# A change to a kernel

A Trainium2 kernel in raw Bass. Each change is traced through the code before it is run; then its result is given, and at the end why.

## The inputs

From the reference program:

~~~python
D_MODEL = 1024
BATCH = 1
SEQ = 512
DEPTH = 2
N_MIXERS = 2
N_POOL_LAYERS = (DEPTH + N_MIXERS - 1) // N_MIXERS
N_MLA_LAYERS = DEPTH // N_MIXERS
EXPAND = 2
POOL_WIDTH = EXPAND * D_MODEL
POOL_WINDOWS = (2, 4, 8, 16)
N_POOL_GROUPS = len(POOL_WINDOWS)
POOL_GROUP = POOL_WIDTH // N_POOL_GROUPS
N_HEADS = 16
QK_NOPE_DIM = 128
QK_ROPE_DIM = 64
QK_HEAD_DIM = QK_NOPE_DIM + QK_ROPE_DIM
V_HEAD_DIM = 128
Q_LORA_RANK = 384
KV_LORA_RANK = 256
MLA_WIDTH = N_HEADS * V_HEAD_DIM
MLA_IN_WIDTH = Q_LORA_RANK + KV_LORA_RANK + QK_ROPE_DIM + MLA_WIDTH
ROPE_THETA = 10000.0
Q_BLOCK = 128
EPS = 1e-6
DEPTH_2 = 1
ATT_PATTERNS = ((128, 1), (512, 4), (2048, 16))
ATT_GROUPS = len(ATT_PATTERNS)
ATT_HEADS = 8
ATT_HEAD_DIM = 64
ATT_WIDTH = ATT_HEADS * ATT_HEAD_DIM
ATT_BLOCK = 128
RWKV_WIDTH = D_MODEL
RWKV_HEAD_DIM = 64
RWKV_HEADS = RWKV_WIDTH // RWKV_HEAD_DIM
DECAY_LORA = 64
AAA_LORA = 64
GATE_LORA = 160
D_FF = 2816
CONV_WIDTH = 3
N_BRANCHES = 2
RMS_EPS = 1e-6
def setup_inputs(seed=0):
    out = dict(first_inputs(seed))
    for name, value in second_inputs(seed + 1).items():
        if name != "x":
            out[name + "_2"] = value
    return out
def setup_inputs(seed=0):
    import zlib
    import numpy as np
    out = dict(_drawn_inputs(seed))
    spreads = {}
    factors = {'pool_norm': 3.812,
     'pool_scale': 6.007,
     'mla_norm': 8.0,
     'mla_q_norm': 8.0,
     'mla_kv_norm': 8.0,
     'b_ada_2': 2.833,
     'norm1_w_2': 6.232,
     'b_gate_2': 8.0,
     'w2_2': 173.986,
     'a0_2': 8.0,
     'k_k_2': 200.0,
     'k_a_2': 8.0,
     'lnx_w_2': 200.0,
     'lnx_b_2': 200.0,
     'norm2_w_2': 29.568,
     'conv_b_2': 64.0,
     'w0_2': 7.651,
     'w_att_out_2': 2.76}
    for name, (base, spread) in spreads.items():
        noise = np.random.default_rng([zlib.crc32(name.encode()), seed]).standard_normal(out[name].shape)
        drawn = base * np.exp(spread * noise) if base else spread * noise
        out[name] = __import__('jax').numpy.asarray(drawn.astype(out[name].dtype))
    for name, factor in factors.items():
        out[name] = (out[name] * factor).astype(out[name].dtype)
    return out
~~~

## The kernel

This version passes the check below. Parts that the changes do not touch are left out, as marked.

~~~python
from contextlib import ExitStack, nullcontext
import numpy as np
import concourse.bass as bass
from concourse import mybir
P = 128
S = 512
D = 1024
DT = D // P
EPS = 1e-6
POOL_WINDOWS = (2, 4, 8, 16)
PAD = 16
HEADS = 16
# ... lines 13 to 21 left out
CH = 64
CHUNKS = S // CH
PAIRS = D // P
RWKV_IN = 3 * D + 64 + 64 + 160
GATE0 = ATT_IN + RWKV_IN
GN_EPS = 64e-5
D_FF = 2816
# ... lines 29 to 34 stand in the diff
TWO_PI = (6.28125, 0.00193500518798828125, 3.0199159795074593e-07)
PI_IN = 3.14159250259399414
F32 = mybir.dt.float32
F32R = mybir.dt.float32r
# ... lines 39 to 52 left out
VEC_ALL = sum(r for _, r in VEC_ROWS)
VEC_TILES = -(-VEC_ALL // P)
STREAM = [("pool", 4, 6), ("pool_out", 2, 4), ("lat", 1, 4), ("mz", 1, 2), ("heads", 1, 26), ("mla_out", 2, 2),
          ("att", 3, 6), ("lora", 1, 2), ("rkv", PAIRS, 3), ("mix", 4, 2), ("wo", 2, 2), ("up", 11, 2),
          ("down", 2, 6)]
STRIP0 = {}
for _name, _n, _m in STREAM:
    STRIP0[_name] = sum(n * m for _, n, m in STREAM[:len(STRIP0)])
# ... lines 61 to 112 left out
        before = sum(2 if k % m != 1 else 1 for k in range(n + 1) if (k - n) % 2 == 0)
        return (STRIP0[ph] // 2 + before) * 16
    before = STRIP0[ph] // 2 + j // 2 + 1
# ... lines 116 to 139 left out
LEVELS = (
# ... lines 141 to 167 left out
def build(nc, a, out):
    with ExitStack() as ctx:
        def sb(name, shape, dt=F32, stack=None):
            return (stack or ctx).enter_context(nc.sbuf_tensor(name, shape, dt))
        sems = {}
        def sem(name):
            if name not in sems:
                sems[name] = ctx.enter_context(nc.semaphore(name))
            return sems[name]
        bank = [ctx.enter_context(nc.psum_tensor(f"bank{b}", [P, S], F32)) for b in range(8)]
# ... lines 178 to 188 left out
        sq = sb("sq", [P, 2 * S])
# ... lines 190 to 205 left out
        key_floor, key_rise = spare[:, 12:13], spare[:, 13:14]
# ... lines 207 to 210 left out
        gneps_c = sb("gneps_c", [P, 1])
# ... lines 212 to 214 left out
        def tile(buf, i):
            return buf[:, i * S:(i + 1) * S]
# ... lines 217 to 260 left out
        with ExitStack() as st:
# ... lines 262 to 276 left out
            with ExitStack() as st2:
                yr = sb("yr", [P, PAIRS * S], F32, st2)
                with ExitStack() as st3:
                    wlow = sb("wlow", [P, S], F32, st3)
                    glow = sb("glow", [P, 2 * S], F32, st3)
                    lw2 = sb("lw2", [P, P], F32, st3)
                    lg2 = sb("lg2", [P, 2 * P], F32, st3)
                    mid = sb("mid", [P, CHUNKS], F32, st3)
                    fade = [sb(f"fade{b}", [P, CHUNKS], F32, st3) for b in range(2)]
                    pcol = [sb(f"pcol{b}", [P, 16], F32, st3) for b in range(3)]
                    aT = [sb(f"aT{b}", [P, S], F32, st3) for b in range(2)]
                    rT = [sb(f"rT{b}", [P, S], F32, st3) for b in range(2)]
                    bonus = [sb(f"bonus{b}", [P, S], F32, st3) for b in range(2)]
                    vT = [sb(f"vT{b}", [P, S], F32, st3) for b in range(2)]
                    vtok = sb("vtok", [P, S], F32, st3)
                    bN = [sb("bN", [P, S], F32, st3), tile(xT, 4)]
                    kN = sb("kN", [P, S], F32, st3)
                    bT = sb("bT", [P, S], F32, st3)
                    kkT = sb("kkT", [P, S], F32, st3)
                    Gak = sb("Gak", [P, S], F32, st3)
                    Gqb = [sb("Gqb", [P, S], F32, st3), tile(xT, 5)]
                    Gqk = sb("Gqk", [P, S], F32, st3)
                    rhs = sb("rhs", [P, CH], F32, st3)
# ... lines 300 to 306 stand in the diff
                    lwd = sb("lwd", [P, S], F32, st3)
                    restart = sb("restart", [P, S], F32, st3)
                    inv_D = sb("inv_D", [P, S], F32, st3)
                    inv_DA = sb("inv_DA", [P, S], F32, st3)
                    inv_U = sb("inv_U", [P, S], F32, st3)
                    inv_E16 = sb("inv_E16", [P, S], F32, st3)
                    inv_E32 = sb("inv_E32", [P, S], F32, st3)
                    glowL = sb("glowL", [P, S], F32R, st3)
                    lw2L = sb("lw2L", [P, P], F32R, st3)
                    lg2L = sb("lg2L", [P, 2 * P], F32R, st3)
                    aa = inv
# ... lines 318 to 320 left out
                    gn_x, gn_y, gn_sq, gn_dev = inv_DA, inv_U, inv_E16, inv_E32
# ... lines 322 to 342 left out
        V, A, G, M = nc.vector, nc.scalar, nc.gpsimd, nc.tensor
        products_done, raw_split = sem("products_done"), sem("raw_split")
        raw_loaded = [sem(f"raw_loaded{b}") for b in range(2)]
        evac = [sem(f"bank_taken{b}") for b in range(4)]
# ... lines 347 to 349 left out
        fill = lambda ph, b: FILL0[ph][b]
        def out_tile_taken(ph, t):
            b = (t // 2 % 2) * 2 + t % 2
            return evac[b], fill(ph, b) + t // 4 + 1
        def lora_loads(p):
            return ((lw2[0:64, :], a["w2_2"][0, :, p * P:(p + 1) * P]),
                    (lw2[64:128, :], a["a2_2"][0, :, p * P:(p + 1) * P]))
        def gate_bank(p):
            return bank[6 if p < PAIRS - 1 else 2]
        def gate_dst(p, j):
# ... lines 360 to 365 stand in the diff
            return (whi3, wlo3) if i % 2 else (whi[1], wlo[1])
        def mix_gate(i, j, half):
            if i % 2 == 0:
                return tile((sq, hf)[j], half)
# ... lines 370 to 386 left out
        LAT = ((0, 256), (256, 256), (512, 128), (640, 64))
# ... lines 388 to 448 left out
        def _(sp):
# ... lines 450 to 455 left out
            for ph, n, m in STREAM:
# ... lines 457 to 464 left out
                def load_strips(i):
                    for j in range(m):
                        s = STRIP0[ph] + i * m + j
                        par = s % 2 if ph == "rkv" else j % 2
# ... lines 469 to 471 left out
                        if src is None:
                            for t in range(2):
                                c0 = (GATE0 if j == 2 else ATT_IN) + t * D + i * P
                                sp.dma_start(dst[:, :, t * P:(t + 1) * P], w_in2[:, :, c0:c0 + P])\
                                    .then_inc(raw_loaded[par], 16)
                            continue
                        sp.dma_start(dst, src).then_inc(raw_loaded[par], 16)
# ... lines 479 to 504 left out
        def _(pool):
# ... lines 506 to 547 left out
            def split_ready(i, j):
                if i == 0 or (i, j) == (1, 1):
                    pool.wait_ge(products_done, done_value(STRIP0["mix"] - 1, 1))
                if i == 1 and j == 1:
                    pool.wait_ge(sem("rk.bon"), PAIRS)
# ... lines 553 to 557 left out
            def split_tile(hi, lo, x, signal):
                G.tensor_scalar(hi, x, 1.0, 1.0, ALU.mult, ALU.mult)
                pool.drain()
                G.tensor_tensor(lo, x, f32(hi), ALU.subtract).then_inc(sem(signal), 1)
# ... lines 562 to 592 left out
            def split_strips(ph, n, m, i):
                    for j in range(m):
                        s = STRIP0[ph] + i * m + j
                        par = s % 2 if ph == "rkv" else j % 2
                        _, K, W = strip_source(ph, i, j)
                        pool.wait_ge(raw_loaded[par], loaded_value(ph, i, j, m))
# ... lines 599 to 614 left out
                        else:
                            mid = first_half(K) * W
                            parts = [[x[:, c] for x in (r, h, l)] for c in (slice(0, mid), slice(mid, K * W))]
                        for r_, h_, l_ in parts:
                            G.tensor_scalar(h_, r_, 1.0, 1.0, ALU.mult, ALU.mult)
                            pool.drain()
                            G.tensor_tensor(l_, r_, f32(h_), ALU.subtract).then_inc(raw_split, 1)
# ... lines 622 to 657 left out
        def act_rms(act, name, width, src=None):
            if src is None:
                act.wait_ge(sem("norm.sum"), NORM0[name]["sum"] + 1)
            A.activation(rms4[:, :], bank[7][:, 0:4] if src is None else src, ACT.Sqrt, scale=1.0 / width, bias=eps_c[:, 0:1]).then_inc(sem("norm.rms"), 1)
# ... lines 662 to 679 left out
            pe.wait_ge(sem("norm.sq"), NORM0[name]["sq"] + n)
# ... lines 681 to 705 left out
        def add_squares(dve, name, d, which=None):
            dve.wait_ge(sem("norm.sq"), NORM0[name]["sq"] + (d if which is None else 2 * d + which) + 1)
            acc, x = (tile(hf, 0) if which else inv[:, :]), tile(sq, d % 2 if which is None else which)
            dve.drain()
            add = V.tensor_tensor(acc, acc, x, ALU.add) if d else V.tensor_copy(acc, x)
            add.then_inc(sem("norm.acc"), 1)
        def dve_inverse(dve, name):
            dve.wait_ge(sem("norm.rms"), NORM0[name]["rms"] + 1)
            V.reciprocal(rinv4[:, :], rms4[:, :]).then_inc(sem("norm.inv"), 1)
# ... lines 715 to 747 left out
        def _(pe):
# ... lines 749 to 765 left out
            def bank_free(ph, b, n):
                if isinstance(n, int) and fill(ph, b) + n == 0:
                    return
                pe.wait_ge(evac[b], fill(ph, b) + n)
# ... lines 770 to 883 left out
            for j in range(2, 4):
                s, par, w = STRIP0["lat"] + j, j % 2, LAT[j][1]
                bank_free("lat", par * 2, 1)
                product(bank[par * 2][0:w, :], par, w, 0, w, h_out, half_at=1, strip=s).then_inc(products_done, 1)
# ... lines 888 to 981 left out
            def attention(i):
                def scores(qb):
                    w = (qb + 1) * P
                    if qb > 0:
                        pe.wait_ge(sem("m.exp"), i * 8 + 2 * qb)
# ... lines 987 to 995 left out
                def turned(u):
                    qb, h = divmod(u, 2)
                    U = i * 8 + u
# ... lines 999 to 1076 left out
            for g in range(3):
# ... lines 1078 to 1090 left out
                def scores(u):
                    U = units_before + u
                    if U >= 4:
                        pe.wait_ge(sem("att.exp"), U - 2)
# ... lines 1095 to 1136 left out
                def values_taken(banks):
                    for b in banks:
                        pe.wait_ge(evac[b], fill("att", b) + 3 * g + 3)
                def turned(u):
                    U = units_before + u
                    pe.wait_ge(sem("att.exp"), U + 1)
# ... lines 1143 to 1206 left out
            def rkv_slice(p, odd, n):
                z, k = divmod(n, DT)
                z = (1, 0, 2)[z]
                s, W, c0 = STRIP0["rkv"] + p * 3 + z // 2, (256, 256, P)[z], z % 2 * P
                slot = (odd + z // 2) % 2
                if k == 0:
                    bank_free("rkv", z, p)
# ... lines 1214 to 1230 left out
            def lora_products(q):
                pe.wait_ge(sem("lw.ld"), (q + 1) * 32)
                if q == 0:
                    pe.wait_ge(sem("lora.act"), 1)
# ... lines 1235 to 1241 stand in the diff
                pe.wait_ge(sem("lw.split"), q + 1)
                pe.wait_ge(sem("wlow.split"), 1)
                for n, (w, x) in enumerate(((lw2H, wlowH), (lw2H, wlowL), (lw2L, wlowH))):
                    for rows, dst in ((slice(0, 64), lora_bank(q)), (slice(64, 128), bank[7])):
                        mm = M.matmul(dst[:, :], w[rows, :], x[rows, :], start=(n == 0), stop=(n == 2))
                mm.then_inc(sem("rk.lora"), 1)
            def key_norms(q):
# ... lines 1249 to 1255 stand in the diff
            def bonus_sums(q):
                pe.wait_ge(sem("rk.bon"), q + 1)
                if q >= 2:
                    pe.wait_ge(sem("gt.taken"), 2 * q + 2)
                M.matmul(bank[6][:, :], same[64][:, :], Rr[:, :], start=True, stop=True)\
                    .then_inc(sem("rk.bs"), 1)
            def variances(p):
                pe.wait_ge(sem("gn.q"), p + 1)
                M.matmul(bank[4][:, :], same[64][:, :], gn_sq[:, :], start=True, stop=True).then_inc(sem("gn.v"), 1)
            def gate(p, bonus_taken):
                pe.wait_ge(sem("lg.ld"), (p + 1) * 64)
                pe.wait_ge(sem("rk.bonus"), bonus_taken)
                pe.wait_ge(sem("rk.y"), p + 1)
                dst = gate_bank(p)
# ... lines 1270 to 1276 left out
            def wide_part(q):
                def rkv(lo, hi):
# ... lines 1279 to 1281 left out
                rkv(0, 2)
# ... lines 1283 to 1290 left out
                rkv(8, 16)
                if q >= 2:
                    key_norms(q)
                rkv(16, 20)
# ... lines 1295 to 1298 left out
                rkv(20, 24)
                if q == 1:
                    key_norms(1)
            def gates(q):
                pe.wait_ge(evac[0], fill("rkv", 0) + q + 1)
                for n in range(3 * DT):
                    gate_part(q, n)
                pe.wait_ge(sem("rk.bonus"), q)
# ... lines 1307 to 1309 left out
            def mix_part(kind, i, half, k, n):
                K, dst = (4 if kind == "a" else PAIRS), bank[MIX_BANK[kind][i % 2][half]]
                if n == 0 and k == 0:
                    if i >= 2:
                        pe.wait_ge(sem("mx.att_taken" if kind == "a" else "mx.r_taken"), 2 * (i - 2) + half + 1)
                    elif (kind, i, half) == ("r", 0, 1):
# ... lines 1316 to 1321 stand in the diff
                    strip_ready(STRIP0["mix"] + 2 * i + (kind == "r"), int(k > 0))
                if n == 0 and half == 0 and i == 0:
                    if kind == "a":
                        pe.wait_ge(sem("mx.at"), k + 1)
# ... lines 1326 to 1357 left out
            def chunk_products(dst, left, right, lo=0, hi=CHUNKS, start=None):
                for c in range(lo, hi):
                    cs = slice(c * CH, (c + 1) * CH)
                    for rows in HEAD_ROWS:
                        R = right[rows, 0:CH] if right is identity or right is centre else right[rows, cs]
# ... lines 1363 to 1365 left out
            def gram(q, name):
                b, left, right = {"D": (1, bT, aT[q % 2]), "A": (0, aT[q % 2], bT), "ak": (7, kkT, aT[q % 2]),
                                  "qb": (0, bT, rT[q % 2]), "qk": (7, kkT, rT[q % 2])}[name]
                if name == "D":
                    pe.wait_ge(sem("rk.kr"), q + 1)
                    pe.wait_ge(evac[1], fill("rkv", 1) + min(q + 1 + (q == 0), PAIRS))
                elif name == "A":
# ... lines 1373 to 1379 stand in the diff
                    pe.wait_ge(sem("rk.te"), q * 3 + 2)
                chunk_products(bank[b], left, right).then_inc(sem("rk.gram"), 1)
            def turn(b, x, signal, by=identity):
                chunk_products(bank[b], x, by).then_inc(sem(signal), 1)
            def level(q, k, w):
                left, right, _ = LEVELS[k][w]
                if k == 0 and w == 0:
                    pe.wait_ge(sem("rk.ge"), q * 8 + GRAM_TAKEN["DA"])
                elif k == 0:
                    pe.wait_ge(sem("rk.bonus"), min(q + (q == 0), PAIRS))
# ... lines 1390 to 1396 left out
                               identity if right == "I" else inv_t[right]).then_inc(sem(f"inv.pe{w}"), 1)
# ... lines 1398 to 1443 left out
            def started(b, left, right, hi=CHUNKS):
                return chunk_products(bank[b], left, right, 0, hi, start=0)
            def chain(p):
                par = p % 2
# ... lines 1448 to 1455 left out
                    else:
                        beside_last_chain(2 * step)
                        beside_last_chain(2 * step + 1)
                pe.wait_ge(sem("rk.ge"), p * 8 + GRAM_TAKEN["qk"])
# ... lines 1460 to 1474 stand in the diff
                        pe.wait_ge(sem("sq.st"), p * (CHUNKS - 1) + c)
                        each_head(bank[2][:, cs], aT[par][:, cs], state, False).then_inc(sem("sq.r"), 1)
                        each_head(bank[3][:, cs], state, rT[par][:, cs], False)
                    between(c * 3)
                    pe.wait_ge(sem("sq.re"), p * CHUNKS + c + 1)
                    each_head(bank[5][:, cs], inverse[par][:, cs], rhs, True).then_inc(sem("sq.sa"), 1)
                    between(c * 3 + 1)
                    pe.wait_ge(sem("sq.se"), p * CHUNKS + c + 1)
                    if c + 1 < CHUNKS:
                        mm = each_head(bank[4][:, cs], bN[par][:, cs], sa, False)
# ... lines 1485 to 1489 left out
                    mm = each_head(bank[3][:, cs], sa, Gqb[par][:, cs], False)
                    if c + 1 == CHUNKS:
# ... lines 1492 to 1502 left out
            pe.wait_ge(evac[0], fill("rkv", 0) + 1)
# ... lines 1504 to 1507 left out
            for step in range(1, 24):
                prepare(0, step)
                for n in range(*GATES_BESIDE.get(step, (0, 0))):
# ... lines 1511 to 1517 stand in the diff
                if p + 2 < PAIRS:
                    wide_part(p + 2)
                    gates(p + 2)
# ... lines 1521 to 1586 left out
            pe.wait_ge(sem("norm.sq"), n0["sq"] + DT)
# ... lines 1588 to 1590 left out
        def _(act):
# ... lines 1592 to 1610 left out
            for g in range(4):
                s0 = STRIP0["pool"] + 6 * g
                for t in range(4):
# ... lines 1614 to 1617 left out
                    A.copy(upad[n % 2][:, PAD:PAD + S], bank[t][:, :]).then_inc(evac[t], 1)
# ... lines 1619 to 1629 left out
            A.activation(tile(ang, 1), tile(ang, 0), ACT.Sin, scale=0.5).then_inc(sem("trig.s"), 1)
            def take_latent(t):
                s, half, b = ((0, 0, 0), (0, 1, 1), (1, 0, 2), (1, 1, 3), (2, 1, 0))[t]
                product_ready(STRIP0["lat"] + s, half)
                A.copy(lat_t[t], bank[b][:, :]).then_inc(evac[b], 1)
# ... lines 1635 to 1638 left out
            A.activation(tile(hf, 0), lat_t[3], ACT.Square).then_inc(sem("norm.sq"), 1)
            take_latent(4)
            act.drain()
            A.activation(tile(hf, 1), lat_t[4], ACT.Square).then_inc(sem("norm.sq"), 1)
# ... lines 1643 to 1657 left out
            def take_queries(i):
                head_products("q", i, 0)
                for h in range(2):
                    b = HEAD_USE[f"q{h}", i][0]
                    A.copy(tile(qT, h), bank[b][:, :]).then_inc(evac[b], 1)
            def take_keys(i):
                head_products("kv", i, 0)
                for h in range(2):
                    b = HEAD_USE[f"k{h}", i][0]
                    A.activation(tile(kT, h), bank[b][:, :], ACT.Copy, scale=QK_SCALE).then_inc(evac[b], 1)
            def take_values(i):
# ... lines 1669 to 1671 left out
                for n, name in enumerate(("va", "vb")):
                    b = HEAD_USE[name, i][0]
                    A.copy(vN[:, n * 512:(n + 1) * 512], bank[b][:, :]).then_inc(evac[b], 1)
            def take_condition(i):
                b = HEAD_USE["ada", i][0]
                act.wait_ge(sem("ada.col"), i + 1)
                A.copy(ada[:, i * 6:(i + 1) * 6], bank[b][:, 0:6]).then_inc(evac[b], 1)
            def upper_part(t):
                act.wait_ge(sem("m.y"), t // 2 * 4 + 4)
                A.copy(y2H[:, t * S:(t + 1) * S], tile(zm, t)).then_inc(sem("m.hi"), 1)
            def attention(i):
                def exponentials(u):
# ... lines 1684 to 1687 left out
                    A.activation(prob[n][:, 0:w], score_bank[u % 2][:, 0:w], ACT.Exp, bias=stat[:, n:n + 1],
                                 accum_out=stat[:, 4 + n:5 + n]).then_inc(sem("m.exp"), 1)
                def take_turned(u):
# ... lines 1691 to 1694 left out
                    A.copy(probT[u % 2][:, 0:w], turn_bank[:, 0:w]).then_inc(sem("m.te"), 1)
# ... lines 1696 to 1764 left out
            for g in range(3):
# ... lines 1766 to 1776 left out
                def exponentials(u):
                    h, blocks = units[u]
                    U = units_before + u
# ... lines 1780 to 1782 left out
                    for qb, kb0, nk, c0 in att_rows(blocks):
                        n = g * 32 + qb * ATT_HEADS + h
                        ex = A.activation(ap_[U % 2][:, c0:c0 + nk * P], bank[score_slot(U)][:, c0:c0 + nk * P],
                                          ACT.Exp, bias=nmax[:, n:n + 1], accum_out=den[:, n:n + 1])
                    ex.then_inc(sem("att.exp"), 1)
                exponentials(0)
                exponentials(1)
                for b in range(4):
                    product_ready(sg + 5, b // 2)
                    A.copy(tile(av, b), bank[b][:, :]).then_inc(evac[b], 1)
                def take_pair(u):
                    h = units[u][0]
                    act.wait_ge(sem("att.pv"), units_before + u + 1)
                    A.copy(tile(num[g], h // 2), bank[7][:, :]).then_inc(sem("att.num"), 1)
# ... lines 1797 to 1804 left out
            act.wait_ge(sem("att.exp"), units_before)
# ... lines 1806 to 1818 left out
            A.activation(fac[:, :], fac[:, :], ACT.Exp).then_inc(sem("st.e"), 1)
# ... lines 1820 to 1830 left out
                    act.dma_start(dst, src).then_inc(sem("lw.ld"), 16)
            def sigmoids(q):
                act.wait_ge(sem("rk.lora"), q + 1)
                if q > 0:
# ... lines 1835 to 1842 stand in the diff
                for g in range(3):
                    f = (fac0 if g == 0 else fac[:, 32 * g:32 * g + 32])[:, :]
                    f = f.rearrange("p (k h) -> p k h", k=4)[:, :, 2 * pr:2 * pr + 2]
                    A.copy(spread[g][:, :].rearrange("p (k h e) -> p k h e", k=4, h=2),
                           f.unsqueeze(3).to_broadcast([P, 4, 2, 64])).then_inc(sem("cmb.f"), 1)
                if pr == 0:
                    act.wait_ge(evac[2], fill("lora", 2) + 1)
                    A.activation(wlow[0:64, :], wlow[0:64, :], ACT.Tanh).then_inc(sem("lora.act"), 1)
                if pr == 1:
                    for b in (0, 3):
                        act.wait_ge(evac[b], fill("lora", b) + 1)
                    A.activation(tile(glow, 0), tile(glow, 0), ACT.Sigmoid)
                    for r0 in (64, 32):
                        A.activation(glow[r0:r0 + 32, S:2 * S], glow[0:32, S:2 * S], ACT.Sigmoid)
                    A.activation(glow[0:32, S:2 * S], glow[0:32, S:2 * S], ACT.Sigmoid).then_inc(sem("lora.act"), 1)
# ... lines 1858 to 1866 left out
            def load_mix_gates(i):
                act.wait_ge(sem("gt.kept"), 16 * (2 * i + 2))
                if i < 2:
                    act.wait_ge(sem("rk.bon"), PAIRS)
# ... lines 1871 to 1877 left out
            def mix_gates(i):
                act.wait_ge(sem(f"mx.gates{i % 2}"), i // 2 * 64 + 64)
                for j in range(2):
                    for half in range(2):
                        g = mix_gate(i, j, half)
# ... lines 1883 to 1905 stand in the diff
                A.activation(out_[:, :], bank[z][:, :], ACT.Copy, scale=pcol[q % 3][:, 11 + z:12 + z])\
                    .then_inc(sem(f"rk.first{z}"), 1)
            def wide_part(q):
                more = q < PAIRS
# ... lines 1910 to 1918 left out
                if more:
                    act.wait_ge(sem("rk.bon"), q)
                    first_term(q, 1, Kr)
# ... lines 1922 to 1925 left out
                if more:
                    act.wait_ge(sem("rk.bs"), q)
                    first_term(q, 0, Rr)
                    key_lengths(q)
                    act.wait_ge(sem("rk.bonus"), q - 1)
                    act.wait_ge(sem("rk.tv"), q - 1)
                    first_term(q, 2, vT[q % 2])
            def take_gate(q, turn):
# ... lines 1934 to 1940 left out
                A.copy(tile(xT, q % 2 * 2 + j), gate_dst(q, j)[:, :]).then_inc(sem("gt.taken"), 1)
# ... lines 1942 to 1944 left out
            def chain(p):
                def take_right_side(c):
                    act.wait_ge(sem("sq.r"), p * CHUNKS + c + 1)
                    A.copy(rhs[:, :], bank[2][:, c * CH:(c + 1) * CH]).then_inc(sem("sq.re"), 1)
                for c in range(CHUNKS):
                    cs = slice(c * CH, (c + 1) * CH)
                    take_right_side(c)
                    act.wait_ge(sem("sq.sa"), p * CHUNKS + c + 1)
                    A.copy(sa[:, :], bank[5][:, cs]).then_inc(sem("sq.se"), 1)
                    if c + 1 < CHUNKS:
                        act.wait_ge(sem("sq.s"), p * (CHUNKS - 1) + c + 1)
# ... lines 1956 to 1959 left out
                A.activation(gn_y[:, :], bank[3][:, :], ACT.Copy, scale=SCAN_SCALE ** -2).then_inc(sem("gn.y"), 1)
                A.activation(gn_sq[:, :], bank[3][:, :], ACT.Square, scale=SCAN_SCALE ** -2).then_inc(sem("gn.q"), 1)
# ... lines 1962 to 1966 left out
            act.wait_ge(sem("rk.bon"), 1)
# ... lines 1968 to 1994 left out
            with act.Fori(0, 11) as i:
                s0 = STRIP0["up"] + i * 2
                for t in range(4):
# ... lines 1998 to 2000 left out
                    A.activation(tile(sq if t < 2 else hf, t % 2), bank[t][:, :], ACT.Identity,
                                 scale=dcol("conv_w_2", n + 4 * FT), bias=dcol("conv_b_2", n))\
                        .then_inc(sem("up.tap"), 1)
                    if t >= 2:
                        act.wait_ge(evac[t - 2], fill("up", t - 2) + i + 1)
# ... lines 2006 to 2010 left out
            for d in range(DT - 1):
# ... lines 2012 to 2014 left out
                A.activation(tile(sq, d % 2), xt[d], ACT.Square).then_inc(sem("norm.sq"), 1)
# ... lines 2016 to 2025 left out
            for t in (1, 3):
                y = ytok[:, t * D:(t + 1) * D]
                A.activation(y, y, ACT.Copy, scale=rinv4[:, t:t + 1]).then_inc(sem("fin.act"), 1)
        @block.vector
        def _(dve):
# ... lines 2031 to 2111 left out
            def residual(ph, strips, last, name, gate=None, squares=(None,)):
                for t in range(DT):
                    product_ready(STRIP0[ph] + t // 4 * 2 * strips + t // 2 % 2 * strips + last, t % 2)
                    b = t // 2 % 2 * 2 + t % 2
                    add = V.tensor_tensor(xt[t], bank[b][:, :], xt[t], ALU.add) if gate is None else \
                        V.scalar_tensor_tensor(xt[t], bank[b][:, :], ada[:, gate + t:gate + t + 1], xt[t],
                                               ALU.mult, ALU.add)
                    add.then_inc(evac[b], 1)
# ... lines 2120 to 2156 left out
            V.reciprocal(over_rms4("n_kv")[:, :], ms4[:, :]).then_inc(sem("norm.inv"), 1)
# ... lines 2158 to 2170 left out
            def take_ropes(i):
# ... lines 2172 to 2176 left out
                V.tensor_tensor(qrope[:, :], tile(sq, 0), tile(sq, 1), ALU.add).then_inc(sem("qrope"), 1)
            def lower_part(t):
                dve.wait_ge(sem("m.hi"), t + 1)
                V.tensor_tensor(tile(y2L, t), tile(zm, t), f32(y2H[:, t * S:(t + 1) * S]),
                                ALU.subtract).then_inc(sem("m.lo"), 1)
            def attention(i):
# ... lines 2183 to 2200 left out
                def divide(u):
                    w, n = (u // 2 + 1) * P, u % 4
                    dve.wait_ge(sem("m.exp"), i * 8 + u + 1)
# ... lines 2204 to 2283 left out
            def take_out(g):
                for j in range(2):
                    product_ready(HEAD_S["o", g], j)
                    b = HEAD_USE[f"o{j}", g][0]
                    V.tensor_tensor(xt[2 * g + j], bank[b][:, :], xt[2 * g + j], ALU.add).then_inc(evac[b], 1)
# ... lines 2289 to 2324 left out
            for g in range(3):
                units = att_units(g)
                def maxima(u):
                    h, blocks = units[u]
                    U = units_before + u
# ... lines 2330 to 2332 left out
                    for run in runs:
                        qb, _, nk, c0 = run[0]
# ... lines 2335 to 2340 left out
                def take_turned(u):
                    U = units_before + u
# ... lines 2343 to 2387 left out
            def by_chunk(x):
                return x.rearrange("p (c t) -> p c t", c=CHUNKS)
            def masked(dst, x, name):
                m = chunk_mask[name][:, :].unsqueeze(1).to_broadcast([P, CHUNKS, CH])
                return V.tensor_tensor(by_chunk(dst[:, :]), by_chunk(x[:, :]), m, ALU.mult)
            def columns_of(q):
                pc = pcol[q % 3]
                V.tensor_copy(pc[:, 0:3], vec[:, mu:mu + 24].rearrange("p (j r) -> p j r", j=3)[:, :, q:q + 1])
                w0 = VEC0["w0_2"]
                V.tensor_copy(pc[:, 3:10], vec[:, w0:w0 + 56].rearrange("p (j r) -> p j r", j=7)[:, :, q:q + 1])
                V.tensor_copy(pc[:, 10:11], one_minus_ka[:, q:q + 1])
                V.tensor_copy(pc[:, 11:14], one_minus_mu[:, 0:24].rearrange("p (j r) -> p j r", j=3)[:, :, q:q + 1])
                dve.drain()
                V.memset(pc[:, 14:15], 0.0).then_inc(sem("rk.pc"), 1)
            def take_product(q, z, out_):
                pc = pcol[q % 3]
                product_ready(STRIP0["rkv"] + q * 3 + z // 2, (1, 0, 1)[z])
                if q >= 1:
                    dve.wait_ge(sem(f"rk.first{z}"), q)
                    V.scalar_tensor_tensor(out_[:, 1:S], bank[z][:, 0:S - 1], pc[:, z:z + 1], out_[:, 1:S],
                                           ALU.mult, ALU.add).then_inc(evac[z], 1)
                else:
                    shifted(bank[z], pc[:, z:z + 1], pc[:, 11 + z:12 + z], out_[:, :]).then_inc(evac[z], 1)
# ... lines 2411 to 2467 stand in the diff
                dve.drain()
            def wide_part(q):
                more = q < PAIRS
                if q >= 2:
                    dve.wait_ge(sem("gn.y"), q - 1)
# ... lines 2473 to 2480 left out
                if more:
                    take_product(q, 0, Rr)
# ... lines 2483 to 2486 left out
            def prepared(q):
# ... lines 2488 to 2494 left out
                def take_level(k):
                    for w, (_, _, to) in enumerate(LEVELS[k]):
# ... lines 2497 to 2534 left out
            def combine(pr):
# ... lines 2536 to 2543 left out
                V.tensor_tensor(tile(at, pr).rearrange("p (q b) -> p b q", b=4), n_[1].rearrange("p (b q) -> p b q", b=4),
                                n_[0].rearrange("p (q b) -> p b q", b=4), ALU.add).then_inc(sem("att.at"), 1)
# ... lines 2546 to 2579 left out
            for i in range(4):
                for half in range(2):
                    g = mix_gate(i, 0, half)
                    dve.wait_ge(sem("mx.sig"), i * 4 + half + 1)
# ... lines 2584 to 2586 left out
                for half in range(2):
                    y, g = mix_gate(i, 0, half), mix_gate(i, 1, half)
                    dve.wait_ge(sem("mx.sig"), i * 4 + half + 3)
# ... lines 2590 to 2603 left out
            with dve.Fori(0, 11) as i:
                for t in range(4):
# ... lines 2606 to 2611 left out
                    V.scalar_tensor_tensor(acc[:, 2:S], u[:, 0:S - 2], dcol("conv_w_2", n), acc[:, 2:S],
                                           ALU.mult, ALU.add).then_inc(evac[t], 1)
# ... lines 2614 to 2625 left out
            for t in range(DT):
                product_ready(STRIP0["down"] + t // 4 * 6 + t // 2 % 2 * 3 + 2, t % 2)
                b = t // 2 % 2 * 2 + t % 2
                V.scalar_tensor_tensor(xt[t], bank[b][:, :], ada[:, 5 * DT + t:5 * DT + t + 1], xt[t],
                                       ALU.mult, ALU.add).then_inc(evac[b], 1)
# ... lines 2631 to 2663 left out
~~~

## The check

Each version is built for the chip and then run in the instruction-level simulator with its race detector on. The run must end, and the outputs must be finite and agree with the reference within bounds. A version can fail by a data race, a semaphore race, a deadlock, NaN or inf, wrong values, a read of memory that it has not written, or a refusal by the build. The simulator fills memory that was never written with NaN and refuses most reads of bytes that still belong to an earlier tile.

## Change 1, to the kernel above

~~~diff
--- before.py
+++ after.py
@@ -29,6 +29,7 @@
 FT = D_FF // P
 DOWN_K = (8, 8, 6)
 SCAN_SCALE = 2.0 ** -20
+DECAY_RATE = float(np.exp(-0.5))
 KEY_MIN = 1e-12
 BIG = 1e30
 ROUND = 1.5 * 2.0 ** 23
@@ -300,7 +301,7 @@
                     sa = sb("sa", [P, CH], F32, st3)
                     state = sb("state", [P, CH], F32, st3)
                     cc = sb("cc", [P, S], F32, st3)
-                    kk = sb("kk", [P, S], F32, st3)
+                    sb("beside_keys", [P, S], F32, st3)
                     epos = sb("epos", [P, S], F32, st3)
                     Rr = sb("Rr", [P, S], F32, st3)
                     Kr = sb("Kr", [P, S], F32, st3)
@@ -360,6 +361,10 @@
             return bank[GATE_BANK[min(p, 2)][j]]
         def lora_bank(q):
             return bank[5 if q else 3]
+        def deviation_tile(p):
+            return bank[4] if p < PAIRS - 1 else gn_dev
+        def decay_tiles(q):
+            return (bank[5], bank[7], bank[7]) if q else (lwd, cc, epos)
         def mix_slot(kind, i):
             if kind == "a":
                 return whi[0], wlo[0]
@@ -1235,7 +1240,7 @@
                     pe.wait_ge(evac[3], fill("lora", 3) + 1)
                     pe.wait_ge(sem("att.num"), 12)
                 else:
-                    pe.wait_ge(sem("rk.sig"), q)
+                    pe.wait_ge(sem("rk.kr"), q)
                 if q == 1:
                     pe.wait_ge(sem("cmb.used"), 4)
                     pe.wait_ge(sem("gt.taken"), 1)
@@ -1249,7 +1254,9 @@
                 pe.wait_ge(sem("rk.sq"), q + 1)
                 if q == 0:
                     pe.wait_ge(sem("rk.sig"), 1)
-                elif q >= 2:
+                else:
+                    pe.wait_ge(sem("rk.bon"), q)
+                if q >= 2:
                     pe.wait_ge(sem("gn.q"), q - 1)
                 M.matmul(bank[3][:, :], same[64][:, :], tile(sq, 0), start=True, stop=True)\
                     .then_inc(sem("rk.ss"), 1)
@@ -1316,6 +1323,7 @@
                         pe.wait_ge(sem("rk.y"), PAIRS)
                     elif (kind, i, half) == ("r", 1, 0):
                         pe.wait_ge(sem("gn.s"), PAIRS)
+                        pe.wait_ge(sem("rk.y"), PAIRS)
                     elif (kind, i, half) == ("r", 1, 1):
                         pe.wait_ge(sem("rk.y"), PAIRS + 1)
                 if n == 0 and half == 0 and k in (0, first_half(K)):
@@ -1373,7 +1381,7 @@
                     pe.wait_ge(sem("gt.taken"), 2 * q + 2)
                     pe.wait_ge(evac[0], fill("rkv", 0) + min(q + 1 + (q == 0), PAIRS))
                 elif name == "ak":
-                    pe.wait_ge(sem("rk.sig"), min(q + 1 + (q == 0), PAIRS))
+                    pe.wait_ge(sem("rk.ex" if q == 0 else "rk.kr"), min(q + 1 + (q == 0), PAIRS))
                 elif name == "qb":
                     pe.wait_ge(sem("rk.ge"), q * 8 + GRAM_TAKEN["E32"])
                 elif name == "qk":
@@ -1460,15 +1468,15 @@
                 pe.wait_ge(sem("rk.te"), p * 3 + 3)
                 pe.wait_ge(evac[2], fill("rkv", 2) + min(p + 2, PAIRS))
                 started(2, Gak, vtok).then_inc(sem("sq.r"), 1)
-                pe.wait_ge(sem("rk.nr"), min(p + 2, PAIRS))
-                started(3, vtok, Gqk)
                 if p >= 1:
-                    pe.wait_ge(sem("gn.s"), p)
+                    pe.wait_ge(sem("rk.y"), p + 1)
                 else:
                     pe.wait_ge(sem("gt.taken"), 4)
                 started(4, kN, vtok, hi=CHUNKS - 1)
+                pe.wait_ge(sem("rk.bon"), min(p + 2, PAIRS))
+                started(3, vtok, Gqk)
                 pe.wait_ge(sem("inv.dve"), (p + 1) * TAKEN_ALL)
-                pe.wait_ge(sem("rk.sig"), min(p + 2, PAIRS))
+                pe.wait_ge(sem("rk.ex"), min(p + 2, PAIRS))
                 for c in range(CHUNKS):
                     cs = slice(c * CH, (c + 1) * CH)
                     if c > 0:
@@ -1511,7 +1519,7 @@
                     if n == 0:
                         pe.wait_ge(sem("cmb.used"), 4)
                     if n == 3 * DT:
-                        pe.wait_ge(sem("rk.sig"), 2)
+                        pe.wait_ge(sem("rk.ex"), 2)
                     gate_part(1, n)
             for p in range(PAIRS):
                 chain(p)
@@ -1835,8 +1843,11 @@
                     act.wait_ge(sem("rk.kr"), q)
                 pc = pcol[q % 3]
                 act.wait_ge(sem("rk.pc"), q + 1)
-                A.activation(lwd[:, :], lora_bank(q)[:, :], ACT.Sigmoid, bias=pc[:, 3:4])
+                A.activation(decay_tiles(q)[0][:, :], lora_bank(q)[:, :], ACT.Sigmoid, bias=pc[:, 3:4])
                 A.activation(aa[:, :], bank[7][:, :], ACT.Sigmoid, bias=pc[:, 4:5]).then_inc(sem("rk.sig"), 1)
+                if q:
+                    act.drain()
+                    A.copy(lwd[:, :], decay_tiles(q)[0][:, :]).then_inc(sem("rk.rate"), 1)
             for pr in range(4):
                 if pr >= 1:
                     act.wait_ge(sem("cmb.pe"), pr)
@@ -1883,23 +1894,30 @@
                         A.activation(g, g, ACT.Sigmoid, bias=col("b_gate_2", j * DT + i * 2 + half))\
                             .then_inc(sem("mx.sig"), 1)
             def key_squares(q):
-                act.wait_ge(sem("rk.kk"), q + 1)
-                A.activation(tile(sq, 0), kk[:, :], ACT.Square).then_inc(sem("rk.sq"), 1)
+                act.wait_ge(sem("rk.pc"), q + 1)
+                act.wait_ge(evac[1], fill("rkv", 1) + q + 1)
+                A.activation(tile(sq, 0), Kr[:, :], ACT.Square, scale=pcol[q % 3][:, 5:6]).then_inc(sem("rk.sq"), 1)
             def key_lengths(q):
                 act.wait_ge(sem("rk.ss"), q + 1)
-                A.activation(tile(sq, 1), bank[3][:, :], ACT.Relu, bias=key_floor)
+                A.activation(bank[3][:, :], bank[3][:, :], ACT.Relu, bias=key_floor)
                 act.drain()
-                A.activation(tile(sq, 1), tile(sq, 1), ACT.Sqrt, bias=key_rise).then_inc(sem("rk.nr"), 1)
+                A.activation(bank[3][:, :], bank[3][:, :], ACT.Sqrt, bias=key_rise).then_inc(sem("rk.nr"), 1)
             def decays(q):
+                _, sums, grown = decay_tiles(q)
                 act.wait_ge(sem("rk.lp"), q + 1)
-                A.activation(epos[:, :], cc[:, :], ACT.Exp)
-                A.activation(fade[q % 2][:, 0:CHUNKS - 1], fade[q % 2][:, 0:CHUNKS - 1], ACT.Exp)
-                A.activation(lwd[:, :], lwd[:, :], ACT.Exp)
-                act.drain()
-                A.activation(cc[:, :], cc[:, :], ACT.Exp, scale=-1.0).then_inc(sem("rk.ex"), 1)
+                A.activation(lwd[:, :], lwd[:, :], ACT.Exp, scale=-DECAY_RATE)
+                A.activation(fade[q % 2][:, 0:CHUNKS - 1], fade[q % 2][:, 0:CHUNKS - 1], ACT.Exp, scale=-DECAY_RATE)
+                if q:
+                    A.activation(cc[:, :], sums[:, :], ACT.Exp, scale=DECAY_RATE)
+                    act.drain()
+                    A.activation(grown[:, :], sums[:, :], ACT.Exp, scale=-DECAY_RATE).then_inc(sem("rk.ex"), 1)
+                else:
+                    A.activation(grown[:, :], sums[:, :], ACT.Exp, scale=-DECAY_RATE)
+                    act.drain()
+                    A.activation(cc[:, :], sums[:, :], ACT.Exp, scale=DECAY_RATE).then_inc(sem("rk.ex"), 1)
             def deviations(p):
                 act.wait_ge(sem("gn.v"), p + 1)
-                A.activation(gn_dev[:, :], bank[4][:, :], ACT.Sqrt, scale=1.0 / 64, bias=gneps_c[:, 0:1])\
+                A.activation(deviation_tile(p)[:, :], bank[4][:, :], ACT.Sqrt, scale=1.0 / 64, bias=gneps_c[:, 0:1])\
                     .then_inc(sem("gn.s"), 1)
             def first_term(q, z, out_):
                 product_ready(STRIP0["rkv"] + q * 3 + z // 2, (1, 0, 1)[z])
@@ -2411,57 +2429,61 @@
                 dve.drain()
             def take_key(q):
                 take_product(q, 1, Kr)
-                V.tensor_scalar(kk[:, :], Kr[:, :], pcol[q % 3][:, 5:6], None, ALU.mult).then_inc(sem("rk.kk"), 1)
             def log_decays(q):
+                rates, sums, _ = decay_tiles(q)
                 dve.wait_ge(sem("rk.sig"), q + 1)
-                V.tensor_scalar(lwd[:, :], lwd[:, :], -float(np.exp(-0.5)), None, ALU.mult)
-                dve.drain()
-                V.tensor_tensor_scan(cc[:, :], restart[:, :], lwd[:, :], 0.0, ALU.mult, ALU.add)
-                dve.drain()
-                V.tensor_copy(mid[:, :], cc[:, CH // 2 - 1:S:CH])
-                dve.drain()
-                V.tensor_tensor(by_chunk(cc[:, :]), by_chunk(cc[:, :]),
+                V.tensor_tensor_scan(sums[:, :], restart[:, :], rates[:, :], 0.0, ALU.mult, ALU.add)
+                dve.drain()
+                V.tensor_copy(mid[:, :], sums[:, CH // 2 - 1:S:CH])
+                dve.drain()
+                V.tensor_tensor(by_chunk(sums[:, :]), by_chunk(sums[:, :]),
                                 mid[:, :].unsqueeze(2).to_broadcast([P, CHUNKS, CH]), ALU.subtract)
                 dve.drain()
-                V.tensor_tensor(fade[q % 2][:, 0:CHUNKS - 1], cc[:, CH - 1:S - CH:CH], mid[:, 1:CHUNKS], ALU.add)
-                V.tensor_tensor(lwd[:, :], cc[:, :], lwd[:, :], ALU.subtract).then_inc(sem("rk.lp"), 1)
+                V.tensor_tensor(fade[q % 2][:, 0:CHUNKS - 1], sums[:, CH - 1:S - CH:CH], mid[:, 1:CHUNKS], ALU.add)
+                if q:
+                    dve.wait_ge(sem("rk.rate"), q)
+                V.tensor_tensor(lwd[:, :], sums[:, :], lwd[:, :], ALU.subtract).then_inc(sem("rk.lp"), 1)
             def key_directions(q):
+                lengths = bank[3]
                 dve.wait_ge(sem("rk.nr"), q + 1)
-                V.reciprocal(tile(sq, 1), tile(sq, 1))
-                dve.drain()
-                V.tensor_tensor(kk[:, :], kk[:, :], tile(sq, 1), ALU.mult)
+                V.reciprocal(lengths[:, :], lengths[:, :])
+                dve.drain()
+                V.scalar_tensor_tensor(lengths[:, :], Kr[:, :], pcol[q % 3][:, 5:6], lengths[:, :], ALU.mult, ALU.mult)
                 dve.drain()
             def decayed_keys(q):
                 pc, par = pcol[q % 3], q % 2
+                direction = change = key = bank[3]
                 dve.wait_ge(sem("rk.ex"), q + 1)
-                V.scalar_tensor_tensor(aT[par][:, :], kk[:, :], -1.0, lwd[:, :], ALU.mult, ALU.mult)
-                V.tensor_tensor(bT[:, :], kk[:, :], aa[:, :], ALU.mult)
-                dve.drain()
-                V.tensor_tensor(bT[:, :], bT[:, :], cc[:, :], ALU.mult)
-                V.tensor_scalar(aa[:, :], aa[:, :], pc[:, 6:7], pc[:, 10:11], ALU.mult, ALU.add)
-                dve.drain()
-                V.tensor_tensor(Kr[:, :], Kr[:, :], aa[:, :], ALU.mult)
-                dve.drain()
-                V.scalar_tensor_tensor(kkT[:, :], Kr[:, :], SCAN_SCALE, cc[:, :], ALU.mult, ALU.mult)
-                V.scalar_tensor_tensor(rT[par][:, :], Rr[:, :], SCAN_SCALE, epos[:, :], ALU.mult, ALU.mult)\
+                V.scalar_tensor_tensor(aT[par][:, :], direction[:, :], -1.0, lwd[:, :], ALU.mult, ALU.mult)
+                dve.drain()
+                V.tensor_tensor(direction[:, :], direction[:, :], cc[:, :], ALU.mult)
+                dve.drain()
+                V.tensor_tensor(bT[:, :], direction[:, :], aa[:, :], ALU.mult).then_inc(sem("rk.ab"), 1)
+                dve.drain()
+                V.tensor_scalar(change[:, :], aa[:, :], pc[:, 6:7], pc[:, 10:11], ALU.mult, ALU.add)
+                dve.drain()
+                V.tensor_tensor(key[:, :], Kr[:, :], change[:, :], ALU.mult)
+                dve.drain()
+                V.scalar_tensor_tensor(kkT[:, :], key[:, :], SCAN_SCALE, cc[:, :], ALU.mult, ALU.mult)
+                V.scalar_tensor_tensor(rT[par][:, :], Rr[:, :], SCAN_SCALE, decay_tiles(q)[2][:, :], ALU.mult, ALU.mult)\
                     .then_inc(sem("rk.kr"), 1)
                 dve.drain()
-                V.scalar_tensor_tensor(Rr[:, :], Kr[:, :], pc[:, 7:8], Rr[:, :], ALU.mult, ALU.mult)\
+                V.scalar_tensor_tensor(Rr[:, :], key[:, :], pc[:, 7:8], Rr[:, :], ALU.mult, ALU.mult)\
                     .then_inc(sem("rk.bon"), 1)
             def take_bonus(q):
                 dve.wait_ge(sem("rk.bs"), q + 1)
                 V.tensor_tensor(bonus[q % 2][:, :], bank[6][:, :], vT[q % 2][:, :], ALU.mult).then_inc(sem("rk.bonus"), 1)
             def finished(p):
-                x, pc = gn_x, pcol[p % 3]
+                dev, pc = deviation_tile(p), pcol[p % 3]
                 dve.wait_ge(sem("gn.s"), p + 1)
-                V.reciprocal(gn_dev[:, :], gn_dev[:, :])
-                dve.drain()
-                V.scalar_tensor_tensor(x[:, :], gn_y[:, :], pc[:, 8:9], gn_dev[:, :], ALU.mult, ALU.mult)
-                dve.drain()
-                V.scalar_tensor_tensor(x[:, :], x[:, :], pc[:, 9:10], bonus[p % 2][:, :], ALU.add, ALU.add)
+                V.reciprocal(dev[:, :], dev[:, :])
+                dve.drain()
+                V.scalar_tensor_tensor(dev[:, :], gn_y[:, :], pc[:, 8:9], dev[:, :], ALU.mult, ALU.mult)
+                dve.drain()
+                V.scalar_tensor_tensor(gn_x[:, :], dev[:, :], pc[:, 9:10], bonus[p % 2][:, :], ALU.add, ALU.add)
                 dve.drain()
                 dve.wait_ge(sem("rk.g"), p + 2)
-                V.tensor_tensor(tile(yr, p), x[:, :], gate_bank(p)[:, :], ALU.mult).then_inc(sem("rk.y"), 1)
+                V.tensor_tensor(tile(yr, p), gn_x[:, :], gate_bank(p)[:, :], ALU.mult).then_inc(sem("rk.y"), 1)
                 dve.drain()
             def late_row(k):
                 split(tile(rH, k), tile(rL, k), tile(yr, k)).then_inc(sem("mx.late"), 1)
~~~

### Trace

1. The diff, in order.
- `DECAY_RATE` is added, exp(-0.5).
- `kk` becomes an unused `beside_keys` of the same size, so the SBUF total is unchanged.
- `deviation_tile` is bank 4 for p < 7. `decay_tiles(q)` is (lwd, cc, epos) at q=0 and (bank 5, bank 7, bank 7) from q=1.
- `lora_products` waits on `rk.kr` q. `key_norms` waits on `rk.bon` q from q=1. `mix_part` gains a `rk.y` wait.
- `gram` "ak" waits on `rk.ex` 2 at q=0 and on `rk.kr` q+1 otherwise.
- `chain` reorders the starts of banks 3 and 4, with waits on `rk.y`, `rk.bon` and `rk.ex`. The pair 1 gate wait becomes `rk.ex` 2.
- `sigmoids` writes rates to bank 5 and adds a copy to `lwd` with `rk.rate`.
- The key square, key length, decay and deviation functions move to banks 3, 7 and 4.
- The Vector functions follow, and `rk.ab` is incremented.

2. Arithmetic of the decay. Formerly `lwd` was -rate·sigmoid, and `cc` its scan. Now the scan holds positive sigmoids, centred by `mid`. `scale=-DECAY_RATE` gives the old `epos`, `fade` and `lwd`, and `scale=DECAY_RATE` gives the old exp(-cc). At q=0, `grown` is epos, read from cc before the drain and the in-place rewrite of cc. At q=1, cc is written from bank 7 first, then bank 7 is rewritten in place after a drain. The signs and orders agree.

3. Operand legality. Does any Vector instruction take two PSUM tensor inputs? The Trainium skill (PSUM) says the second would read as zeros.
- Scan: restart in SBUF, rates in bank 5.
- Centring: bank 7 with mid. `lwd`: bank 7 with lwd.
- Directions: Kr with bank 3. `aT`: bank 3 with lwd. `bT`: bank 3 with aa.
- `kkT`: bank 3 with cc. `rT`: Rr with bank 7. The new Rr: bank 3 with Rr.
- `finished`: gn_y with bank 4, then bank 4 with bonus, then gn_x with the gate bank.

Each has at most one PSUM tensor, and every PSUM write is fp32. No GpSimd instruction is involved. Legality holds.

4. Bank 3 for the keys. `key_norms(q)` writes sums, the scalar engine rewrites them and signals `rk.nr`, and the Vector engine turns them into direction, change and key. The last read is the Rr instruction that signals `rk.bon` q+1. The next `key_norms(q+1)` waits `rk.bon` q+1. `chain(p)` waits `rk.bon` min(p+2, 8) before `started(3, ...)`: 2 at p=0, 5 at p=3, 8 at p=7. Drains separate direction's reads from its overwrites. `Kr` is no longer overwritten by the adapted key, and `key` supplies both uses. Bank 3 closes.

5. Bank 4 for the deviation. `finished(p)` last reads it in the gn_x instruction, before `rk.y` p+1. `chain(p)` waits `rk.y` p+1 at p=1, that is 2; `rk.y` counts one start value if `finished(0)` yields 2, as `("r", 1, 1)` with `PAIRS + 1` suggests. So `chain(1)` waits for `finished(0)`, and `chain(7)` waits 8, for `finished(6)`. The mix entry waits `rk.y` 8 as well. The last pair uses SBUF `gn_dev`. Bank 4 closes.

6. Squares. `key_squares(q)` now reads Kr with `pcol[:, 5:6]`. It waits `rk.pc` q+1 and `evac[1]` fill+q+1, and `take_product` puts that increment on the instruction that finishes Kr. The scale squares to the same kk². The next pair's Kr write is `first_term(q, 1, Kr)` after `rk.bon` q, which follows all Vector uses of Kr. This closes.

7. Sigmoids at q=1. The scalar engine runs
`A.activation(decay_tiles(q)[0][:, :], lora_bank(q)[:, :], ...)`, bank 5 onto bank 5; then
`A.activation(aa[:, :], bank[7][:, :], ...).then_inc(sem("rk.sig"), 1)`, bringing `rk.sig` to 2; then `act.drain()` and
`A.copy(lwd[:, :], decay_tiles(q)[0][:, :]).then_inc(sem("rk.rate"), 1)`, which reads bank 5.
Is the rate tile complete at `rk.sig` 2? Scalar work is strict FIFO and the aa activation completes after it, so the scan's data is sound.

8. The Vector side at q=1: `dve.wait_ge(sem("rk.sig"), q + 1)` passes at 2, then `V.tensor_tensor_scan(sums[:, :], restart[:, :], rates[:, :], ...)` reads all 128 partitions and 512 columns of bank 5. Its wait is met by the aa activation, one instruction before the copy. After the aa activation the copy waits for no Vector signal. `dve.wait_ge(sem("rk.rate"), q)` comes only before the `lwd` subtraction, after the scan, mid copy, centring and fade. It orders the copy against `lwd`, not against the scan.

9. Does any other wait separate the two reads? On the scalar queue only a drain stands between signal and copy, and a drain waits for that engine alone. On the Vector queue nothing stands between `rk.sig` and the scan. The same holds at q=4 (`rk.sig` 5, `rk.rate` 4) and q=7 (`rk.sig` 8, `rk.rate` 7). The data are unchanged, but the Trainium skill (PSUM) states that scalar and Vector reads of one bank and quadrant at once collide, reads against reads included. Here both reads cover bank 5 in all four quadrants. At q=0 the tile is `lwd` in SBUF and there is no copy, so the exposure begins with pair 1.

10. Bank 7 at pairs 0 and 1. `gram(0, "ak")` waits `rk.ex` 2, that is `decays(1)`, then writes bank 7. `decayed_keys(1)` reads bank 7 as `decay_tiles(1)[2]` for rT. Does anything hold "ak" of pair 0 until that read? No: its printed wait is `rk.ex` 2, not `rk.kr` 2. `kkT` is a single buffer that "ak" of pair 0 reads and `decayed_keys(1)` rewrites just before rT, so `decayed_keys(1)` should follow that gram, and rT then reads a gram instead of the decay. The deciding Vector order is left out. If it follows, rT of pair 1 is finite and wrong; if not, the pair is unordered.

11. Bank 5 against the chain. `chain(p)` writes bank 5 after `rk.ex` min(p+2, 8), later than the scan and the copy. This closes. `rk.ab` has no wait in the printed lines and harms nothing there.

12. Weighing. The bank 5 pair is fully printed: the Vector engine, released by `rk.sig`, and the scalar engine, which raises it, read one bank with no order, seven times. It is met when pair 1 is prepared, before outputs are compared. The bank 7 overwrite rests partly on unseen lines and would show as wrong values, or as a race. Whether the detector reports reads against reads is the uncertainty. The forecast is a PSUM bank conflict, with wrong values the next candidate.

Verdict before the run: it fails with a data race (chance of passing: 17 in 100).

### Result

The version failed with a data race.

~~~text
PsumBankConflict: PSUM bank conflict (core 0): Activation READ(bank5) and the earlier DVE READ(bank5) both use PSUM bank 5, partitions 0-31, and nothing orders them: the earlier instruction is DVE instruction #874 and engine Activation is only synchronized with DVE instructions through #872.
Prior Instruction I-18323 : DVE TensorScalarPtr wait:S[rk.sig]>=2 out=[dt.float32@bank7_set:[[512, 128], [1, 512]]] in=[dt.float32@restart_set:[[512, 128], [1, 512]], 0, dt.float32@bank5_set:[[512, 128], [1, 512]]] op0=AluOpType.mult reverse0=False op1=AluOpType.add reverse1=False apply_transpose=False is_tensor_scalar_addr=False is_scalar_tensor_tensor=True is_tensor_tensor_scan=True negate_second_output=False 
Current Instruction I-15506 : ACT TensorCopy out=[dt.float32@lwd_set:[[512, 128], [1, 512]]] in=[dt.float32@bank5_set:[[512, 128], [1, 512]]]  update:S[rk.rate]++1
~~~

## Trying a fix

Step 9 found it: `rk.sig` 2 releases DVE's scan of bank 5 beside Activation's copy. The `rk.rate` wait must precede the scan. Step 10's slip needs mending too: `gram(0, "ak")` reads pair 0's `kkT`, so precedes its rewrite and pair 1's `rT`; `epos` can hold that decay.

~~~diff
--- before.py
+++ after.py
@@ -365,5 +365,5 @@
             return bank[4] if p < PAIRS - 1 else gn_dev
         def decay_tiles(q):
-            return (bank[5], bank[7], bank[7]) if q else (lwd, cc, epos)
+            return (bank[5], bank[7], epos if q == 1 else bank[7]) if q else (lwd, cc, epos)
         def mix_slot(kind, i):
             if kind == "a":
@@ -2433,4 +2433,6 @@
                 rates, sums, _ = decay_tiles(q)
                 dve.wait_ge(sem("rk.sig"), q + 1)
+                if q:
+                    dve.wait_ge(sem("rk.rate"), q)
                 V.tensor_tensor_scan(sums[:, :], restart[:, :], rates[:, :], 0.0, ALU.mult, ALU.add)
                 dve.drain()
@@ -2441,6 +2443,4 @@
                 dve.drain()
                 V.tensor_tensor(fade[q % 2][:, 0:CHUNKS - 1], sums[:, CH - 1:S - CH:CH], mid[:, 1:CHUNKS], ALU.add)
-                if q:
-                    dve.wait_ge(sem("rk.rate"), q)
                 V.tensor_tensor(lwd[:, :], sums[:, :], lwd[:, :], ALU.subtract).then_inc(sem("rk.lp"), 1)
             def key_directions(q):
~~~

The copy now finishes before the scan at every pair from 1 to 7, and it waits for nothing from the Vector engine, so no cycle arises. For pair 1, `rk.ex` 2 follows the last read of bank 7, while `rT` reads `epos`, whose previous reader precedes `rk.kr` 1. No space is added. The main risk is another bank use or a deadlock in left-out orders, notably around the `rk.y` wait for bank 4. Chance of passing: 72 in 100.

The patched version passed the check.

The run confirms the patched version in the simulator, not on a chip. Waiting for `rk.rate` first cures the bank 5 conflict and gives up the scan's overlap with the copy; placing the copy, after its drain, before the `aa` activation should serve too, since `rk.sig` would then follow the copy, but that was not run. So "must precede the scan" is too strict. Pair 1's grown decay returns to SBUF, and that hunk, resting on left-out Vector order, was not tested alone. "it waits for nothing from the Vector engine" is false: `sigmoids` first waits for `rk.kr` q and `rk.pc` q+1. Both waits stand before `rk.sig` q+1, for which the Vector engine waited already, so the moved wait adds no cycle through them.

## Why change 1 failed

The deciding rule is in the Trainium skill (PSUM), and the check enforces it: two engines on one bank and quadrant collide, reads against reads included. Before the change the Vector engine took the rates from `lwd` in SBUF, and there was no copy from bank 5. On a chip, overlap raises `PSUM_COLLISION` and readers mostly get wrong data. Harm is likely, not run.

The trace in hindsight. Steps 7 to 9 decided it, and seven pairs (q = 1 to 7) recounts correctly.

Step 1 is false in that the key square function moves to a bank: `key_squares` still writes `tile(sq, 0)` and reads `Kr`, as step 6 has it.

Step 5 is false in "before `rk.y` p+1": `finished(p)` brings `rk.y` to p+2, as the step itself later has with 2 for `finished(0)`; its chain waits are right. That start value was inferred from the `PAIRS + 1` wait, its increment being left out.

The first result settles that the detector reports reads against reads. Step 10's bank 7 overwrite rested on left-out order and no run showed it. The patched version does not have it: pair 1's grown decay is in `epos`.

To carry over. When an intermediate moves from SBUF into a PSUM bank, check that each access to that bank and quadrant from one engine is ordered against those from another, even at other columns and even where both sides only read. A semaphore raised before the first engine's last read of the bank does not give that order.
